# A change to a kernel

A Trainium2 kernel in raw Bass. Each change is traced through the code before it is run; then its result is given, and at the end why.

## The inputs

From the reference program:

~~~python
D_MODEL = 1024
BATCH = 1
SEQ = 256
DEPTH = 2
N_A_LAYERS = DEPTH // 2
N_B_LAYERS = DEPTH - N_A_LAYERS
RET_HEADS = 4
RET_QK_DIM = D_MODEL // RET_HEADS
RET_V_DIM = 2 * RET_QK_DIM
RET_CHUNK = 128
RET_THETA = 10000.0
RET_IN_WIDTH = 2 * RET_HEADS * RET_QK_DIM + 2 * RET_HEADS * RET_V_DIM
DIFF_HEADS = 8
DIFF_HEAD_DIM = D_MODEL // (2 * DIFF_HEADS)
DIFF_V_DIM = 2 * DIFF_HEAD_DIM
ROPE_THETA = 500000.0
ROPE_DIM = DIFF_HEAD_DIM // 4
Q_BLOCK = 128
PEER_HEADS = 8
PEER_N_KEYS = 128
PEER_N_EXPERTS = PEER_N_KEYS * PEER_N_KEYS
PEER_KEY_DIM = 256
PEER_TOPK = 16
PEER_CHUNK = 128
DN_ALPHA = (2 * DEPTH) ** 0.25
DN_BETA = (8 * DEPTH) ** -0.25
LN_EPS = 1e-5
CHUNK = 64
N_MIXERS = 2
N_MLA_LAYERS = (DEPTH + 1) // 2
N_FOX_LAYERS = DEPTH // 2
D_FF = 256 * ((8 * D_MODEL // 3 + 255) // 256)
PLE_DIM = 256
MLA_HEADS = 8
MLA_NOPE = 128
MLA_ROPE = 64
MLA_V = 128
MLA_Q_LORA = 256
MLA_KV_LORA = 128
ROPE_THETA_2 = 10000.0
FOX_HEADS = 8
FOX_HEAD_DIM = 128
IDX_DIM = 32
def setup_inputs(seed=0):
    out = dict(first_inputs(seed))
    for name, value in second_inputs(seed + 1).items():
        if name != "x":
            out[name + "_2"] = value
    for name, value in third_inputs(seed + 2).items():
        if name != "x":
            out[name + "_3"] = value
    return out
def setup_inputs(seed=0):
    import zlib
    import numpy as np
    out = dict(_drawn_inputs(seed))
    spreads = {}
    factors = {'diff_subln_g': 3.03,
     'mla_q_norm_2': 3.38,
     'mix_norm_3': 2.704,
     'conf_b_pw1_3': 3.858,
     'conf_conv_b_3': 4.665}
    for name, (base, spread) in spreads.items():
        noise = np.random.default_rng([zlib.crc32(name.encode()), seed]).standard_normal(out[name].shape)
        drawn = base * np.exp(spread * noise) if base else spread * noise
        out[name] = __import__('jax').numpy.asarray(drawn.astype(out[name].dtype))
    for name, factor in factors.items():
        out[name] = (out[name] * factor).astype(out[name].dtype)
    return out
~~~

## The kernel

This version passes the check below. Parts that the changes do not touch are left out, as marked.

~~~python
import math
from contextlib import ExitStack
import numpy as np
import concourse.bass as bass
from concourse import mybir
P = 128
SEQ = 256
TT = SEQ // P
D = 1024
KD = D // P
RING = 4
HIGHS = 3
LOWS = 2
PERIOD = 12
UNIT = 1024
PIECE = 512
D_FF = 2816
N_KEYS = 128
# ... lines 19 to 24 stand in the diff
LAM_INIT = 0.8 - 0.6 * math.exp(-0.3)
F32 = mybir.dt.float32
F32R = mybir.dt.float32r
U32 = mybir.dt.uint32
I32 = mybir.dt.int32
ACT = mybir.ActivationFunctionType
ALU = mybir.AluOpType
AX = mybir.AxisListType.X
def constant_tables():
# ... lines 34 to 60 left out
RESIDENT = ("ident", "iota", "causal", "upper", "ones", "cos_att", "sin_att", "cos_idx", "sin_idx", "inv_freq")
# ... lines 62 to 67 left out
class Counter:
    def __init__(self, sem):
        self.sem = sem
        self.planned = 0
    def reserve(self, n):
        base = self.planned
        self.planned += n
        return base
class Own:
    def __init__(self, eng, sem):
        self.eng, self.sem, self.n = eng, sem, 0
# ... lines 79 to 84 left out
class Core:
    def __init__(self, nc, ctx, dram):
        self.nc, self.ctx, self.dram = nc, ctx, dram
# ... lines 88 to 90 left out
        def sb(name, shape, dt=F32):
            return ctx.enter_context(nc.sbuf_tensor(name, shape, dt))
        self.x = sb("x", [P, TT, D])
        self.xT = (sb("xT_high", [P, KD, SEQ], F32R), sb("xT_low", [P, KD, SEQ], F32R))
        self.ring = sb("ring", [P, RING, UNIT])
        self.high = sb("high", [P, HIGHS, UNIT], F32R)
        self.low = sb("low", [P, LOWS, UNIT], F32R)
        self.arena = sb("arena", [P, 32768])
        self.scratch = sb("scratch", [P, 3 * SEQ + 512])
        self.tables = {}
        tables = constant_tables()
        tables = {name: tables[name] for name in RESIDENT}
        self.n_const = sum(v.shape[1] for v in tables.values())
        self.const = sb("const", [P, self.n_const])
        at = 0
# ... lines 106 to 110 left out
        at = 0
# ... lines 112 to 115 left out
        self.activated = sb("activated", [P, 2, SEQ])
        self.hidden = (sb("hidden_high", [P, 2, SEQ], F32R), sb("hidden_low", [P, 2, SEQ], F32R))
        self.small = sb("small", [P, 256])
# ... lines 119 to 124 left out
        self.acc = ctx.enter_context(nc.psum_tensor("acc", [P, TT, 1024], F32))
        self.bank = ctx.enter_context(nc.psum_tensor("bank", [P, 4, 512], F32))
# ... lines 127 to 129 left out
        self.units_multiplied = self.sem("units_multiplied")
        self.stage_done = self.sem("stage_done")
    def sem(self, name):
        return self.ctx.enter_context(self.nc.semaphore(name))
    def counter(self, name):
        if name not in self.counters:
            self.counters[name] = Counter(self.sem(name))
        return self.counters[name]
    def at(self, off, *dims):
        n = int(np.prod(dims))
        v = self.arena[:, off:off + n]
        return shaped(v, *dims)
    def rows_at(self, n):
        return self.arena[:, 30720 + n * D:30720 + (n + 1) * D]
    def round_unit(self, act, unit, i=0):
# ... lines 145 to 149 left out
    def take_remainder(self, eng, unit, i=0):
# ... lines 151 to 156 left out
    def unit_parts(self, unit, lo, hi):
        return self.high[:, unit % HIGHS, lo:hi], self.low[:, unit % LOWS, lo:hi]
    def take_units(self, n):
        u = self.units
        self.units += n
        return u
def shaped(v, *dims):
# ... lines 164 to 170 left out
    before, after = names[:axis - 1], names[axis - 1:]
# ... lines 172 to 176 left out
    shape = list(grown.shape)
    shape[axis] = n
    return grown.to_broadcast(shape)
def parts(pair, *cut):
    return tuple(v[cut] for v in pair)
def product(pe, out, lhsT, rhs, start, stop):
    pe.matmul(out, lhsT[0], rhs[0], start=start, stop=False)
    pe.matmul(out, lhsT[0], rhs[1], start=False, stop=False)
    return pe.matmul(out, lhsT[1], rhs[0], start=False, stop=stop)
class Stage:
    def __init__(self, core):
        self.core = core
        self.index = len(core.stages)
        core.stages.append(self)
        self.plan()
    def plan(self):
        pass
    def enter(self, eng):
        if self.index:
            eng.wait_ge(self.core.stage_done, self.index)
    def tensor(self, pe):
        pass
    def vector(self, dve, own):
        pass
    def scalar(self, act, own):
        pass
    def gpsimd(self, pool, own):
        pass
    def ready(self, pe, unit, i=0):
        pe.wait_ge(self.core.unit_ready[unit % LOWS], i * (PERIOD // LOWS) + unit // LOWS + 1)
    def round_next(self, act, n, i=0):
        self.core.round_unit(act, n + HIGHS, i)
    def remainder_next(self, dve, n, i=0):
        self.core.take_remainder(dve, n + LOWS, i)
    def weights_end(self):
        return self.unit0 + self.unit_count
    def last_remainders(self, pool, first):
        for unit in range(first, self.weights_end() + LOWS):
# ... lines 215 to 224 left out
        for unit in range(HIGHS):
            c.round_unit(act, unit)
    def gpsimd(self, pool, own):
        for unit in range(LOWS):
            self.core.take_remainder(pool, unit)
class Fetch(Stage):
    def __init__(self, core, dst, src):
        self.dst, self.src = dst, src
        super().__init__(core)
    def plan(self):
        self.loaded = self.core.counter("fetched")
        self.loaded0 = self.loaded.reserve(16)
    def gpsimd(self, pool, own):
        self.enter(pool)
        pool.dma_start(self.dst, self.src).then_inc(self.loaded.sem, 16)
    def vector(self, dve, own):
        self.enter(dve)
        dve.wait_ge(self.loaded.sem, self.loaded0 + 16)
        dve.tensor_copy(self.core.small[:, 0:1], self.core.const[:, 0:1]).then_inc(self.core.stage_done, 1)
class Transpose(Stage):
    def __init__(self, core, src, dst, chunks, gain=None):
        self.src, self.dst, self.chunks, self.gain = src, dst, chunks, gain
        super().__init__(core)
    def plan(self):
        self.groups = [(t, c0, min(4, self.chunks - c0)) for t in range(TT) for c0 in range(0, self.chunks, 4)]
        self.turned = self.core.counter("tile_transposed")
        self.turned0 = self.turned.reserve(len(self.groups))
        self.plan_copies()
# ... lines 253 to 279 left out
    def __init__(self, core, src, chunks=KD, gain=None, at=0, held=28672):
        self.held = core.at(held, 4, 512)
        super().__init__(core, src, parts(core.xT, slice(None), slice(at, at + chunks)), chunks, gain)
# ... lines 283 to 287 left out
        self.rounded = self.core.counter("transpose_rounded")
        self.rounded0 = self.rounded.reserve(n)
# ... lines 290 to 322 left out
    def __init__(self, core, src, at):
        self.src, self.dst = src, parts(core.xT, slice(None), slice(at, at + src.shape[1]))
        super().__init__(core)
    def plan(self):
        self.rounded = self.core.counter("operand_rounded")
        self.rounded0 = self.rounded.reserve(1)
    def scalar(self, act, own):
        self.enter(act)
        act.activation(self.dst[0], self.src, ACT.Copy).then_inc(self.rounded.sem, 1)
    def vector(self, dve, own):
        self.enter(dve)
        dve.wait_ge(self.rounded.sem, self.rounded0 + 1)
        dve.tensor_tensor(self.dst[1], self.src, self.dst[0].bitcast(F32), ALU.subtract).then_inc(
            self.core.stage_done, 1)
class Norm(Stage):
    def __init__(self, core, entries, kind, eps, rows=()):
        self.entries, self.kind, self.eps, self.rows = entries, kind, eps, rows
        super().__init__(core)
# ... lines 341 to 355 left out
    def scalar(self, act, own):
        c, n = self.core, len(self.entries)
        self.enter(act)
        act.wait_ge(self.measured.sem, self.measured0 + 1)
        act.activation(c.root[:, 0:n], c.power[:, 0:n], ACT.Sqrt).then_inc(self.rooted.sem, 1)
    def vector(self, dve, own):
# ... lines 362 to 391 left out
        if self.rows:
# ... lines 393 to 396 left out
            for k in range(len(self.rows)):
                row = c.rows_at(k)
                for e, (_, dst) in enumerate(self.entries):
                    last = dve.tensor_tensor(dst, dst, row, ALU.add if k else ALU.mult)
# ... lines 401 to 410 left out
class TokenMajor(Stage):
    engine = "scalar"
    def __init__(self, core, lhs, kc, widths):
        self.lhs, self.kc, self.widths = lhs, kc, widths
        super().__init__(core)
    def plan(self):
        c = self.core
        self.blocks = len(self.widths)
        self.unit_count = -(-self.kc * self.blocks // 2)
        self.unit0 = c.take_units(self.unit_count)
# ... lines 421 to 424 left out
    def tensor(self, pe):
# ... lines 426 to 428 left out
        for b, width in enumerate(self.widths):
            if b >= 2:
                pe.wait_ge(self.freed.sem, self.freed0 + b - 1)
            for k in range(self.kc):
# ... lines 433 to 437 left out
                for t in range(TT):
                    mm = product(pe, c.acc[:, t, (b % 2) * PIECE:(b % 2) * PIECE + width],
# ... lines 440 to 443 left out
    def evacuate(self, eng, own, b):
        c, width = self.core, self.widths[b]
        for t in range(TT):
            got = c.acc[:, t, (b % 2) * PIECE:(b % 2) * PIECE + width]
# ... lines 448 to 453 left out
        for unit in range(self.unit0, self.weights_end()):
# ... lines 455 to 463 left out
        for unit in range(self.unit0, self.weights_end()):
# ... lines 465 to 470 left out
    def gpsimd(self, pool, own):
        self.last_remainders(pool, max(self.weights_end(), self.unit0 + LOWS))
class Project(TokenMajor):
    def __init__(self, core, lhs, kc, widths, dst, funcs=None):
        self.dst = dst
        self.funcs = funcs or [ACT.Copy] * len(widths)
        super().__init__(core, lhs, kc, widths)
    def keep(self, act, own, b, t, got):
        return act.activation(self.dst[:, t, b * PIECE:b * PIECE + got.shape[-1]], got, self.funcs[b])
class AddTo(TokenMajor):
    engine = "vector"
    def __init__(self, core, lhs, kc, x_scale=1.0):
        self.x_scale = x_scale
        super().__init__(core, lhs, kc, [PIECE] * (D // PIECE))
    def keep(self, dve, own, b, t, got):
        x = self.core.x[:, t, b * PIECE:(b + 1) * PIECE]
        return dve.scalar_tensor_tensor(x, x, self.x_scale, got, ALU.mult, ALU.add)
class GatedAdd(TokenMajor):
    engine = "vector"
    def __init__(self, core, lhs, kc, gate, product):
        self.gate, self.product = gate, product
        super().__init__(core, lhs, kc, [PIECE] * (D // PIECE))
    def keep(self, dve, own, b, t, got):
# ... lines 494 to 498 left out
class FeatureMajor(Stage):
    def __init__(self, core, rhs, kc, chunks, dst, scales=None):
        self.rhs, self.kc, self.chunks, self.dst = rhs, kc, chunks, dst
        self.scales = scales or [1.0] * chunks
        super().__init__(core)
    def plan(self):
        c = self.core
        self.unit_count = -(-self.kc * self.chunks // 8)
        self.unit0 = c.take_units(self.unit_count)
# ... lines 508 to 511 left out
    def tensor(self, pe):
# ... lines 513 to 515 left out
        for j in range(self.chunks):
            if j >= self.slots:
                pe.wait_ge(self.freed.sem, self.freed0 + j - self.slots + 1)
            for k in range(self.kc):
# ... lines 520 to 523 left out
                mm = product(pe, self.slot(j), c.unit_parts(unit, (f % 8) * P, (f % 8 + 1) * P),
                             parts(self.rhs, slice(None), k), start=(k == 0), stop=(k == self.kc - 1))
                if f % 8 == 7 or f == pieces - 1:
                    mm.then_inc(c.units_multiplied, 1)
# ... lines 528 to 533 left out
    def scalar(self, act, own):
        c = self.core
        self.enter(act)
        for unit in range(self.unit0, self.weights_end()):
            if unit < self.weights_end() - 1:
                self.round_next(act, unit)
            for j in range(self.chunks):
                if self.last_unit(j) == unit:
                    act.wait_ge(c.units_multiplied, unit + 1)
                    act.activation(self.dst[:, j, :], self.slot(j), ACT.Copy, scale=self.scales[j]).then_inc(
                        c.stage_done if j == self.chunks - 1 else self.freed.sem, 1)
        self.round_next(act, self.weights_end() - 1)
    def vector(self, dve, own):
        self.enter(dve)
        for unit in range(self.unit0, self.weights_end() - LOWS):
            self.remainder_next(dve, unit)
# ... lines 550 to 557 stand in the diff
        c = self.core
        self.per = self.firsts + 1
        self.unit_count = self.per * self.chunks
        self.unit0 = c.take_units(self.unit_count)
        self.body = PERIOD // self.per
        assert (self.chunks - 2) % self.body == 0 and self.body % 2 == 0
        self.activated = c.counter("chunk_activated")
        self.activated0 = self.activated.reserve(self.chunks)
        self.multiplied = c.counter("hidden_multiplied")
        self.multiplied0 = self.multiplied.reserve(self.chunks)
        self.rounded = c.counter("hidden_rounded")
        self.rounded0 = self.rounded.reserve(self.chunks)
        self.hidden = c.counter("hidden_ready")
        self.hidden0 = self.hidden.reserve(self.chunks)
# ... lines 572 to 577 left out
    def tensor(self, pe):
        core = self.core
        self.enter(pe)
        def first_products(c, i=0):
            for a in range(self.firsts):
                unit = self.first_unit(c) + a
                self.ready(pe, unit, i)
                for k in range(KD):
                    mm = product(pe, self.first_bank(c, a), core.unit_parts(unit, k * P, (k + 1) * P),
                                 parts(core.xT, slice(None), k), start=(k == 0), stop=(k == KD - 1))
                mm.then_inc(core.units_multiplied, 1)
        def last_product(c, i=0):
            pe.wait_ge(self.hidden.sem, i * self.body + self.hidden0 + c + 1)
            unit = self.last_unit(c)
            self.ready(pe, unit, i)
            for t in range(TT):
                for h in range(2):
# ... lines 595 to 601 stand in the diff
        last_product(0)
        with pe.Fori(0, (self.chunks - 2) // self.body) as i:
            for c in range(1, 1 + self.body):
                first_products(c + 1, i)
                last_product(c, i)
        last_product(self.chunks - 1)
    def scalar(self, act, own):
        core = self.core
        self.enter(act)
        def firsts(c, i=0, steady=True):
            unit = self.first_unit(c)
            self.round_next(act, unit, i)
            act.wait_ge(core.units_multiplied, i * PERIOD + unit + 1)
            if steady:
                act.wait_ge(self.hidden.sem, i * self.body + self.hidden0 + c - 1)
            act.activation(core.activated[:, c % 2, :], self.first_bank(c, 0), self.func).then_inc(self.activated.sem, 1)
            for a in range(1, self.firsts):
                self.round_next(act, unit + a, i)
        firsts(0, steady=False)
        firsts(1, steady=False)
# ... lines 622 to 627 left out
    def vector(self, dve, own):
        core = self.core
        self.enter(dve)
        def hide(c, i=0, steady=True):
            unit = self.first_unit(c)
            dve.wait_ge(self.activated.sem, i * self.body + self.activated0 + c + 1)
            if self.gates is None:
                dve.wait_ge(core.units_multiplied, i * PERIOD + unit + 2)
# ... lines 636 to 638 left out
            value = core.activated[:, c % 2, :]
            dve.tensor_tensor(value, value, other, ALU.mult).then_inc(self.multiplied.sem, 1)
            dve.wait_ge(self.multiplied.sem, i * self.body + self.multiplied0 + c + 1)
            if steady:
                dve.wait_ge(core.units_multiplied, i * PERIOD + self.last_unit(c - 2) + 1)
            high, low = parts(core.hidden, slice(None), c % 2)
            dve.tensor_copy(high, value).then_inc(self.rounded.sem, 1)
            dve.wait_ge(self.rounded.sem, i * self.body + self.rounded0 + c + 1)
            dve.tensor_tensor(low, value, high.bitcast(F32), ALU.subtract).then_inc(self.hidden.sem, 1)
        def firsts(c, i=0, steady=True):
# ... lines 649 to 651 left out
        firsts(0, steady=False)
        firsts(1, steady=False)
# ... lines 654 to 658 left out
        dve.wait_ge(core.units_multiplied, self.last_unit(self.chunks - 1) + 1)
        for t in range(TT):
            x = core.x[:, t, :]
            if self.out_scale != 1.0:
                last = dve.scalar_tensor_tensor(x, core.acc[:, t, :], self.out_scale, x, ALU.mult, ALU.add)
            else:
                last = dve.scalar_tensor_tensor(x, x, self.x_scale, core.acc[:, t, :], ALU.mult, ALU.add)
            if t < TT - 1:
                own.step(last)
        last.then_inc(core.stage_done, 1)
    def gpsimd(self, pool, own):
        self.last_remainders(pool, self.weights_end() + 1)
class KeyScores(Stage):
    def __init__(self, core, queries, subkeys, src, scores):
        self.queries, self.subkeys, self.src, self.scores = queries, subkeys, src, scores
        super().__init__(core)
    def plan(self):
# ... lines 676 to 680 left out
        self.kept = c.counter("key_scores_kept")
        self.kept0 = self.kept.reserve(7)
    def gpsimd(self, pool, own):
        pool.wait_ge(self.core.stage_done, self.index - 1)
        pool.dma_start(self.subkeys, self.src).then_inc(self.loaded.sem, 16)
    def tensor(self, pe):
# ... lines 687 to 689 left out
        for g in range(8):
            t, q = g // 4, g % 4
            if g >= 4:
                pe.wait_ge(self.kept.sem, self.kept0 + g - 3)
            for j in range(4):
                mm = pe.matmul(c.bank[:, q, j * P:(j + 1) * P], self.queries[:, 4 * q + j, t * P:(t + 1) * P],
                               self.subkeys[:, 4 * q + j, :], start=True, stop=True)
            mm.then_inc(self.scored.sem, 1)
    def scalar(self, act, own):
        c = self.core
        self.enter(act)
        for g in range(8):
            t, q = g // 4, g % 4
            act.wait_ge(self.scored.sem, self.scored0 + g + 1)
# ... lines 704 to 711 stand in the diff
        self.shifted = c.counter("gates_shifted")
# ... lines 713 to 731 stand in the diff
        self.part = take(2, rows // 2, n)
        self.shift = take(rows // 2, n)
        self.gate = take(rows // 2, n)
        self.total = take(1, rows // 2)
        self.inverse = take(1, rows // 2)
    def top16(self, dve, own, values, rest, best, best_at, rows):
        for r in range(rows):
            own.step(dve.max(best[:, r, 0:8], values[:, r, :]))
        own.settle()
# ... lines 741 to 750 left out
    def vector(self, dve, own):
# ... lines 752 to 755 left out
        keys = self.keys.rearrange("p t h s n -> p (t h) s n")
# ... lines 757 to 762 left out
        dve.tensor_tensor(self.shift, self.top, self.top[:, :, 0:1].to_broadcast([P, groups, n]),
                          ALU.subtract).then_inc(self.shifted.sem, 1)
# ... lines 765 to 772 left out
        iota = c.tables["iota"][:, 0:n]
        for s in range(2):
            own.step(dve.tensor_tensor(hit, spread(self.part[:, s, :, :], 3, n),
                                       spread(spread(iota, 1, n), 1, groups), ALU.is_equal))
            own.settle()
            own.step(dve.tensor_tensor(hit, hit, spread(keys[:, :, s, :], 2, n), ALU.mult))
            own.settle()
            for t in range(TT):
                g = slice(t * PEER_HEADS, (t + 1) * PEER_HEADS)
                own.step(dve.tensor_reduce(self.routes[:, t, 1 + s, :].rearrange("p (g r) -> p g r", r=n),
# ... lines 783 to 788 stand in the diff
        own.settle()
        for t in range(TT):
            g = slice(t * PEER_HEADS, (t + 1) * PEER_HEADS)
            last = dve.tensor_tensor(self.routes[:, t, 0, :].rearrange("p (g r) -> p g r", r=n), self.gate[:, g, :],
                                     spread(self.inverse[:, 0, g], 2, n), ALU.mult)
# ... lines 794 to 859 stand in the diff
        super().__init__(core)
    def plan(self):
        self.turned = self.core.counter("second_tile_rotated")
        self.turned0 = self.turned.reserve(1)
    def part(self, eng, own, t, at):
        r = self.r
        done = []
        for view in self.views:
            heads = view.shape[2]
            one, two = view[:, t, :, 0:r], view[:, t, :, r:2 * r]
# ... lines 870 to 880 left out
    def gpsimd(self, pool, own):
        self.enter(pool)
        size = sum(4 * v.shape[2] * self.r for v in self.views)
        self.part(pool, own, 1, self.products + size).then_inc(self.turned.sem, 1)
    def vector(self, dve, own):
# ... lines 886 to 888 left out
        dve.tensor_copy(self.core.small[:, 0:1], self.core.const[:, 0:1]).then_inc(self.core.stage_done, 1)
class RetentionScores(Stage):
    HEADS, VD = 4, 512
    def __init__(self, core, qT, kT, v, decay, y, held):
        self.qT, self.kT, self.v, self.decay, self.y, self.held = qT, kT, v, decay, y, held
        super().__init__(core)
    def plan(self):
# ... lines 896 to 902 left out
        self.kept = c.counter("head_kept")
        self.kept0 = self.kept.reserve(self.HEADS - 1)
    BLOCKS = ((0, 0), (0, 1), (1, 1))
    def tensor(self, pe):
        c = self.core
        self.enter(pe)
        def score(h):
            if h >= 2:
                pe.wait_ge(self.decayed.sem, self.decayed0 + h - 1)
            for n, (j, i) in enumerate(self.BLOCKS):
                for k in range(2):
                    mm = pe.matmul(c.bank[:, h % 2, n * P:(n + 1) * P], self.kT[:, 2 * h + k, j * P:(j + 1) * P],
                                   self.qT[:, 2 * h + k, i * P:(i + 1) * P], start=(k == 0), stop=(k == 1))
            mm.then_inc(self.scored.sem, 1)
        def mix(h):
            pe.wait_ge(self.decayed.sem, self.decayed0 + h + 1)
            if h >= 1:
                pe.wait_ge(self.kept.sem, self.kept0 + h)
            for n, (j, i) in enumerate(self.BLOCKS):
                mm = pe.matmul(c.bank[:, 2 + i, :], self.held[:, h % 2, n * P:(n + 1) * P],
# ... lines 923 to 947 left out
class Multiply(Stage):
    def __init__(self, core, out, a, b):
        self.out, self.a, self.b = out, a, b
        super().__init__(core)
    def plan(self):
        self.second = self.core.counter("second_tile_multiplied")
        self.second0 = self.second.reserve(1)
    def gpsimd(self, pool, own):
        self.enter(pool)
        pool.tensor_tensor(self.out[:, 1], self.a[:, 1], self.b[:, 1], ALU.mult).then_inc(self.second.sem, 1)
# ... lines 958 to 962 left out
class Attention(Stage):
    HEADS = 8
    SPANS = ((0, P), (P, 3 * P))
    def __init__(self, core, terms, mask, scale, value, out, dv, scratch, maps=1, lam=None, row_add=None):
        self.terms, self.mask, self.scale, self.value, self.out, self.dv = terms, mask, scale, value, out, dv
        self.scratch, self.maps, self.lam, self.row_add = scratch, maps, lam, row_add
        super().__init__(core)
    def plan(self):
        c, n = self.core, self.HEADS
        self.marks = {}
        for name in ("scored", "maxed", "exped", "turned", "turned_kept", "mixed"):
            counter = c.counter("attention_" + name)
# ... lines 975 to 979 left out
        at = self.scratch
# ... lines 981 to 1117 left out
    def __init__(self, core, dst, copies):
        self.dst, self.copies = dst, copies
        super().__init__(core)
# ... lines 1121 to 1129 left out
    def __init__(self, core, neg_lam, gain, products):
        self.neg_lam, self.gain, self.products = neg_lam, gain, products
        super().__init__(core)
    def plan(self):
        c = self.core
        self.row = c.at(28928, 256)
        self.loaded, self.dotted, self.exped = (c.sem(n) for n in ("lambda_loaded", "lambda_dotted", "lambda_exped"))
# ... lines 1137 to 1162 left out
    def __init__(self, core, cos, sin, held):
        self.cos, self.sin, self.held = cos, sin, held
        super().__init__(core)
    def plan(self):
        c = self.core
        self.loaded, self.reduced = c.sem("positions_loaded"), c.sem("angles_reduced")
# ... lines 1169 to 1180 left out
        ang, turns, low, arg = (self.held[:, n, :] for n in range(4))
# ... lines 1182 to 1207 left out
    def __init__(self, core, cum, neg, pick, held):
        self.cum, self.neg, self.pick, self.held = cum, neg, pick, held
        super().__init__(core)
    def plan(self):
        c = self.core
        self.unit_count = 1
        self.unit0 = c.take_units(self.unit_count)
# ... lines 1215 to 1246 left out
        z, low, ln, logs = (self.held[:, n] for n in range(4))
# ... lines 1248 to 1271 left out
class SelectKeys(Stage):
    H = 8
    def __init__(self, core, qT, kT, w, mask, scratch):
        self.qT, self.kT, self.w, self.mask, self.scratch = qT, kT, w, mask, scratch
        super().__init__(core)
# ... lines 1277 to 1302 left out
    def vector(self, dve, own):
# ... lines 1304 to 1307 left out
        for h in range(self.H):
# ... lines 1309 to 1311 left out
            for i, (lo, hi) in enumerate(Attention.SPANS):
# ... lines 1313 to 1315 left out
                else:
                    last = dve.scalar_tensor_tensor(score, self.relu[:, h % 2, lo:hi], w, score, ALU.mult, ALU.add)
# ... lines 1318 to 1335 left out
class ShortConv(Stage):
    CH, TAPS = 4, 3
    def __init__(self, core, bcu, padded, held, out):
        self.bcu, self.padded, self.held, self.out = bcu, padded, held, out
        super().__init__(core)
# ... lines 1341 to 1357 left out
class GluConv(Stage):
    TAPS, MINE = 31, 5
    def __init__(self, core, ag, sig, padded, products, out):
        self.ag, self.sig, self.padded, self.products, self.out = ag, sig, padded, products, out
        super().__init__(core)
# ... lines 1363 to 1367 left out
    def scalar(self, act, own):
# ... lines 1369 to 1378 left out
        def multiply(n, i=0, steady=True):
# ... lines 1380 to 1383 left out
            act.activation(self.products[:, slot, ch, :], self.padded[:, self.MINE + ch, bass.ds(tap, SEQ)], ACT.Copy,
                           scale=c.col["conf_conv"][:, bass.ds(tap + (self.MINE + ch) * self.TAPS, 1)]).then_inc(
# ... lines 1386 to 1415 left out
    def gpsimd(self, pool, own):
        c, theirs = self.core, KD - self.MINE
        self.enter(pool)
        def add(n, i=0, first=False):
# ... lines 1420 to 1423 left out
            acc = self.out[:, self.MINE + ch, :]
# ... lines 1425 to 1430 left out
class TransposeSwish(Transpose):
    def __init__(self, core, src, held, gain, bias):
        self.bias = bias
        super().__init__(core, src, held, KD, gain)
    def plan_copies(self):
        assert len(self.groups) <= 4
        self.swished, self.rounded = self.core.sem("swish_ready"), self.core.sem("swish_rounded")
# ... lines 1438 to 1449 left out
    def vector(self, dve, own):
        self.enter(dve)
        high, low = self.core.xT
        for g, (t, c0, n) in enumerate(self.groups):
# ... lines 1454 to 1457 left out
            last = dve.tensor_tensor(low[cut], self.dst[cut], high[cut].bitcast(F32), ALU.subtract)
# ... lines 1459 to 1461 left out
class BackTranspose(Stage):
    def __init__(self, core, src, dst):
        self.src, self.dst = src, dst
        super().__init__(core)
    def plan(self):
        self.turned = self.core.counter("tile_transposed")
        self.turned0 = self.turned.reserve(4)
# ... lines 1469 to 1477 left out
    def vector(self, dve, own):
# ... lines 1479 to 1486 left out
        last.then_inc(c.stage_done, 1)
class AddRow(Stage):
    def __init__(self, core, row):
        self.row = row
        super().__init__(core)
    def plan(self):
        self.loaded = self.core.counter("rows_loaded")
        self.loaded0 = self.loaded.reserve(16)
    def gpsimd(self, pool, own):
        c = self.core
        self.enter(pool)
        pool.dma_start(c.rows_at(0), c.dram["rows"][self.row:self.row + 1, :].to_broadcast([P, D])).then_inc(
            self.loaded.sem, 16)
    def vector(self, dve, own):
# ... lines 1501 to 1504 left out
        dve.tensor_tensor(c.x[:, 1, :], c.x[:, 1, :], c.rows_at(0), ALU.add).then_inc(c.stage_done, 1)
class Store(Stage):
    def scalar(self, act, own):
# ... lines 1508 to 1510 left out
        act.dma_start(c.dram["out"].rearrange("(t p) d -> p t d", p=P), c.x[:, :, :]).then_inc(stored, 16)
# ... lines 1512 to 1514 left out
def post_norm(c, layer, which):
    n = 2 * layer + which
    Norm(c, rows_of(c), "ln", 1e-5, rows=(ROWS["ln_g"] + n, ROWS["ln_b"] + n))
    TransposeSplit(c, c.x)
def pre_norm(c, gain):
    y = c.at(26624, TT, D)
    Norm(c, [(c.x[:, t, :], y[:, t, :]) for t in range(TT)], "rms", 1e-6)
    TransposeSplit(c, y, gain=gain)
def peer(c, layer):
# ... lines 1524 to 1537 stand in the diff
def heads(v, n):
    return v.rearrange("p t (h d) -> p t h d", h=n)
def at_tile(ap):
    return lambda i: ap[:, i * P:(i + 1) * P]
def first_block(c):
    TransposeSplit(c, c.x)
    retention(c)
    post_norm(c, 0, 0)
    peer(c, 0)
# ... lines 1547 to 1551 left out
def retention(c):
    proj = c.at(0, TT, 6144)
    tables = c.at(30720, 2048)
# ... lines 1555 to 1591 left out
def second_block(c):
    for layer in range(2):
# ... lines 1594 to 1598 left out
        gate, gated, pT = c.at(0, TT, D), c.at(2048, TT, D), c.at(4096, 2, SEQ)
# ... lines 1600 to 1604 left out
def mla(c):
    low = c.at(0, TT, 512)
# ... lines 1607 to 1650 left out
    for layer in range(2):
# ... lines 1652 to 1691 left out
def build(nc, dram, plan=None):
    with ExitStack() as ctx:
# ... lines 1694 to 1706 left out
        def _(sp):
            def load(unit, i=0):
                if unit >= RING:
                    sp.wait_ge(c.unit_ready[unit % LOWS], i * (RING // LOWS) + (unit - RING) // LOWS + 1)
# ... lines 1711 to 1747 left out
def standing_units(w):
    k, n = w.shape
    chunks = -(-n // P)
# ... lines 1751 to 1755 left out
    return pieces.reshape(-1, 8, P, P).transpose(0, 2, 1, 3).reshape(-1, P, UNIT)
def loop_units(firsts, last):
    n = len(last)
    out = [f[0] for f in firsts]
    for c in range(n):
        if c + 1 < n:
            out += [f[c + 1] for f in firsts]
        out.append(last[c])
    return np.stack(out)
# ... lines 1765 to 1771 stand in the diff
    yield moving_units(i["ret_w_in"][0])
    yield moving_units(i["ret_w_out"][0][:D])
    yield moving_units(i["ret_w_out"][0][D:])
    yield from peer_units(i["peer_w_q"][0], i["peer_u"][0], i["peer_v"][0])
    yield moving_units(i["diff_w_q"][0])
    yield moving_units(i["kv_w"])
    yield moving_units(i["diff_w_out"][0])
    yield from peer_units(i["peer_w_q"][1], i["peer_u"][1], i["peer_v"][1])
    for layer in range(2):
# ... lines 1781 to 1800 left out
    for layer in range(2):
        gate, up, down = (i[f"ffn_w_{n}_3"][layer] for n in ("gate", "up", "down"))
# ... lines 1803 to 1830 left out
def arrays_of(i):
    tables = constant_tables()
# ... lines 1833 to 1843 left out
def kernel(**inputs):
# ... lines 1845 to 1848 left out
    dram = {n.removesuffix("_dram"): nc.dram_tensor(n, a.shape, mybir.dt.from_np(a.dtype), kind="ExternalInput").ap()
            for n, a in arrays.items()}
    dram["out"] = nc.dram_tensor("out_dram", (SEQ, D), F32, kind="ExternalOutput").ap()
# ... lines 1852 to 1855 left out
~~~

## The check

Each version is built for the chip and then run in the instruction-level simulator with its race detector on. The run must end, and the outputs must be finite and agree with the reference within bounds. A version can fail by a data race, a semaphore race, a deadlock, NaN or inf, wrong values, a read of memory that it has not written, or a refusal by the build. The simulator fills memory that was never written with NaN and refuses most reads of bytes that still belong to an earlier tile.

## Change 1, to the kernel above

~~~diff
--- before.py
+++ after.py
@@ -19,6 +19,7 @@
 TOPK = 16
 PEER_HEADS = 8
 DSA_TOPK = 64
+AHEAD = 3 * PERIOD
 NEG = -1.0e30
 MARK = -3.0e38
 DN_ALPHA = 4.0 ** 0.25
@@ -550,8 +551,8 @@
     def gpsimd(self, pool, own):
         self.last_remainders(pool, max(self.weights_end(), self.unit0 + LOWS))
 class ExpertLoop(Stage):
-    def __init__(self, core, chunks, firsts, func, x_scale, out_scale, gates=None):
-        self.chunks, self.firsts, self.func = chunks, firsts, func
+    def __init__(self, core, chunks, firsts, func, x_scale, out_scale, gates=None, begun=False):
+        self.chunks, self.firsts, self.func, self.begun = chunks, firsts, func, begun
         self.x_scale, self.out_scale, self.gates = x_scale, out_scale, gates
         super().__init__(core)
     def plan(self):
@@ -595,7 +596,7 @@
                     mm = product(pe, core.acc[:, t, h * PIECE:(h + 1) * PIECE],
                                  parts(core.hidden, slice(None), c % 2, slice(t * P, (t + 1) * P)),
                                  core.unit_parts(unit, h * PIECE, (h + 1) * PIECE),
-                                 start=(c == 0), stop=(c == self.chunks - 1))
+                                 start=(c == 0 and not self.begun), stop=(c == self.chunks - 1))
             mm.then_inc(core.units_multiplied, 1)
         first_products(0)
         first_products(1)
@@ -704,8 +705,8 @@
             act.activation(self.scores[:, t, 4 * q:4 * q + 4, :], shaped(c.bank[:, q, :], 4, P), ACT.Copy).then_inc(
                 c.stage_done if g == 7 else self.kept.sem, 1)
 class Route(Stage):
-    def __init__(self, core, scores, routes, scratch):
-        self.scores, self.routes, self.scratch = scores, routes, scratch
+    def __init__(self, core, scores, routes, scratch, store):
+        self.scores, self.routes, self.scratch, self.store = scores, routes, scratch, store
         super().__init__(core)
     def plan(self):
         c = self.core
@@ -713,19 +714,23 @@
         self.shifted0 = self.shifted.reserve(1)
         self.exped = c.counter("gates_exponentiated")
         self.exped0 = self.exped.reserve(1)
+        self.unit_count = self.ahead = self.store.shape[1]
+        self.unit0 = c.take_units(self.unit_count)
+        self.activated = c.counter("chunk_activated")
+        self.activated0 = self.activated.reserve(self.ahead)
+        rows, n = 2 * 16, TOPK
+        self.rest = c.at(0, rows, P)
+        self.sums_rest = c.at(0, rows // 2, n * n)
         at = self.scratch
-        rows, n = 2 * 16, TOPK
         def take(*dims):
             nonlocal at
             v = c.at(at, *dims)
             at += int(np.prod(dims))
             return v
-        self.rest = take(rows, P)
         self.best = take(rows, n)
         self.best_at = take(rows, n).bitcast(U32)
         self.keys = take(TT, PEER_HEADS, 2, n)
         self.sums = take(rows // 2, n * n)
-        self.sums_rest = take(rows // 2, n * n)
         self.top = take(rows // 2, n)
         self.top_at = take(rows // 2, n).bitcast(U32)
         self.part_at = take(2, rows // 2 * n).bitcast(U32)
@@ -783,6 +788,7 @@
                                            hit[:, g, :, :], AX, ALU.add))
             own.settle()
         dve.wait_ge(self.exped.sem, self.exped0 + 1)
+        dve.wait_ge(self.activated.sem, self.activated0 + self.ahead)
         own.step(dve.tensor_reduce(self.total[:, 0, :], self.gate, AX, ALU.add))
         own.settle()
         own.step(dve.reciprocal(self.inverse[:, 0, :], self.total[:, 0, :]))
@@ -794,66 +800,185 @@
             if t < TT - 1:
                 own.step(last)
         last.then_inc(c.stage_done, 1)
-    def scalar(self, act, own):
+    def tensor(self, pe):
+        c = self.core
+        self.enter(pe)
+        def first_products(n, i=0, steady=True):
+            if steady:
+                pe.wait_ge(self.activated.sem, i * PERIOD + self.activated0 + n - 3)
+            unit = self.unit0 + n
+            self.ready(pe, unit, i)
+            for k in range(KD):
+                mm = product(pe, c.bank[:, n % 4, 0:SEQ], c.unit_parts(unit, k * P, (k + 1) * P),
+                             parts(c.xT, slice(None), k), start=(k == 0), stop=(k == KD - 1))
+            mm.then_inc(c.units_multiplied, 1)
+        for n in range(PERIOD):
+            first_products(n, steady=n >= 4)
+        with pe.Fori(0, self.ahead // PERIOD - 1) as i:
+            for n in range(PERIOD, 2 * PERIOD):
+                first_products(n, i)
+    def scalar(self, act, own):
+        c = self.core
         self.enter(act)
+        with act.Fori(0, self.ahead // PERIOD) as i:
+            for n in range(PERIOD):
+                unit = self.unit0 + n
+                self.round_next(act, unit, i)
+                act.wait_ge(c.units_multiplied, i * PERIOD + unit + 1)
+                act.activation(self.store[:, bass.ds(i * PERIOD + n, 1), :].rearrange("p one t -> p (one t)"),
+                               c.bank[:, n % 4, 0:SEQ], ACT.Gelu_apprx_tanh).then_inc(self.activated.sem, 1)
         act.wait_ge(self.shifted.sem, self.shifted0 + 1)
         act.activation(self.gate, self.shift, ACT.Exp).then_inc(self.exped.sem, 1)
+    def gpsimd(self, pool, own):
+        with pool.Fori(0, self.ahead // PERIOD) as i:
+            for n in range(PERIOD):
+                self.core.take_remainder(pool, self.unit0 + n + LOWS, i)
 class SpreadGates(Stage):
-    def __init__(self, core, routesT, onehots, gates):
-        self.routesT, self.onehots, self.gates = routesT, onehots, gates
-        super().__init__(core)
-    def plan(self):
-        c = self.core
-        self.ready = c.counter("onehots_ready")
-        self.ready0 = self.ready.reserve(SEQ)
-        self.placed = c.counter("tokens_placed")
-        self.placed0 = self.placed.reserve(SEQ)
+    BATCH = 4
+    BODY = 4
+    def __init__(self, core, routesT, onehots, gates, store):
+        self.routesT, self.onehots, self.gates, self.store = routesT, onehots, gates, store
+        super().__init__(core)
+    def plan(self):
+        c = self.core
+        self.batches = n = SEQ // self.BATCH
+        self.matched = c.counter("onehots_matched")
+        self.matched0 = self.matched.reserve(n)
+        self.gated = c.counter("onehots_gated")
+        self.gated0 = self.gated.reserve(n)
+        self.placed = c.counter("batches_placed")
+        self.placed0 = self.placed.reserve(n)
         self.kept = c.counter("gates_kept")
-        self.kept0 = self.kept.reserve(SEQ // 4 - 1)
-    def vector(self, dve, own):
-        c = self.core
-        self.enter(dve)
-        iota = c.tables["iota"]
-        def token(t, i=0, steady=True):
-            at = i * 8 + t
+        self.kept0 = self.kept.reserve(n)
+        self.applied = c.counter("gates_applied")
+        self.applied0 = self.applied.reserve(n - 1)
+    def vector(self, dve, own):
+        c, n = self.core, self.BATCH
+        self.enter(dve)
+        iota = spread(c.tables["iota"], 1, n)
+        def match(b, i=0, steady=True):
             if steady:
-                dve.wait_ge(self.placed.sem, i * 8 + self.placed0 + t - 3)
-            first, second = self.onehots[t % 4]
-            dve.tensor_scalar(first, iota, self.routesT[:, 1, bass.ds(at, 1)], self.routesT[:, 0, bass.ds(at, 1)],
-                              ALU.is_equal, ALU.mult)
-            dve.tensor_scalar(second, iota, self.routesT[:, 2, bass.ds(at, 1)], None,
-                              ALU.is_equal).then_inc(self.ready.sem, 1)
-        for t in range(8):
-            token(t, steady=t >= 4)
-        with dve.Fori(0, SEQ // 8 - 1) as i:
-            for t in range(8, 16):
-                token(t, i)
+                dve.wait_ge(self.placed.sem, i * self.BODY + self.placed0 + b - 1)
+            first, second = self.onehots[b % 2]
+            at = i * (self.BODY * n) + b * n
+            for key, out in ((1, first), (2, second)):
+                keys = self.routesT[:, key, bass.ds(at, n)]
+                last = dve.tensor_tensor(out, iota, spread(keys, 2, P), ALU.is_equal)
+            last.then_inc(self.matched.sem, 1)
+        def apply(b, i=0, sem=None):
+            dve.wait_ge(self.kept.sem, i * self.BODY + self.kept0 + b + 1)
+            value = self.store[:, :, bass.ds(i * (self.BODY * n) + b * n, n)]
+            got = c.bank[:, b % 4, :].rearrange("p (t k) -> p k t", t=n)[:, 0:AHEAD, :]
+            dve.tensor_tensor(value, value, got, ALU.mult).then_inc(sem or self.applied.sem, 1)
+        match(0, steady=False)
+        match(1, steady=False)
+        match(2)
+        with dve.Fori(0, (self.batches - self.BODY) // self.BODY) as i:
+            for b in range(self.BODY):
+                match(b + 3, i)
+                apply(b, i)
+        for b in range(self.batches - self.BODY, self.batches):
+            if b + 3 < self.batches:
+                match(b + 3)
+            apply(b, sem=c.stage_done if b == self.batches - 1 else None)
     def tensor(self, pe):
-        c = self.core
+        c, n = self.core, self.BATCH
         self.enter(pe)
-        def token(t, i=0, steady=True):
-            if steady and t % 4 == 0:
-                pe.wait_ge(self.kept.sem, i * 2 + self.kept0 + t // 4 - 1)
-            pe.wait_ge(self.ready.sem, i * 8 + self.ready0 + t + 1)
-            first, second = self.onehots[t % 4]
-            pe.matmul(c.bank[:, t // 4 % 2, t % 4 * P:(t % 4 + 1) * P], first, second,
-                      start=True, stop=True).then_inc(self.placed.sem, 1)
-        for t in range(8):
-            token(t, steady=False)
-        with pe.Fori(0, SEQ // 8 - 1) as i:
-            for t in range(8, 16):
-                token(t, i)
-    def scalar(self, act, own):
-        c = self.core
+        def place(b, i=0, steady=True):
+            if steady:
+                pe.wait_ge(self.applied.sem, i * self.BODY + self.applied0 + b - 3)
+            pe.wait_ge(self.gated.sem, i * self.BODY + self.gated0 + b + 1)
+            first, second = self.onehots[b % 2]
+            for t in range(n):
+                mm = pe.matmul(c.bank[:, b % 4, t * P:(t + 1) * P], first[:, t, :], second[:, t, :].bitcast(F32),
+                               start=True, stop=True)
+            mm.then_inc(self.placed.sem, 1)
+        for b in range(self.BODY):
+            place(b, steady=False)
+        with pe.Fori(0, self.batches // self.BODY - 1) as i:
+            for b in range(self.BODY, 2 * self.BODY):
+                place(b, i)
+    def scalar(self, act, own):
+        c, n = self.core, self.BATCH
         self.enter(act)
-        def keep(g, i, at, sem):
-            act.wait_ge(self.placed.sem, i * 8 + self.placed0 + 4 * g + 4)
-            act.activation(self.gates[:, bass.ds(at, 4), :], shaped(c.bank[:, g % 2, :], 4, P), ACT.Copy).then_inc(sem, 1)
-        with act.Fori(0, SEQ // 8 - 1) as i:
-            keep(0, i, i * 8, self.kept.sem)
-            keep(1, i, i * 8 + 4, self.kept.sem)
-        keep(SEQ // 4 - 2, 0, SEQ - 8, self.kept.sem)
-        keep(SEQ // 4 - 1, 0, SEQ - 4, c.stage_done)
+        def gate(b, i=0):
+            act.wait_ge(self.matched.sem, i * self.BODY + self.matched0 + b + 1)
+            first = self.onehots[b % 2][0]
+            for t in range(n):
+                last = act.activation(first[:, t, :], first[:, t, :], ACT.Copy,
+                                      scale=self.routesT[:, 0, bass.ds(i * (self.BODY * n) + b * n + t, 1)])
+            last.then_inc(self.gated.sem, 1)
+        def keep(b, i=0):
+            act.wait_ge(self.placed.sem, i * self.BODY + self.placed0 + b + 1)
+            act.activation(self.gates[:, bass.ds(i * (self.BODY * n) + b * n, n), :],
+                           shaped(c.bank[:, b % 4, :], n, P)[:, :, AHEAD:], ACT.Copy).then_inc(self.kept.sem, 1)
+        gate(0)
+        with act.Fori(0, self.batches // self.BODY - 1) as i:
+            for b in range(self.BODY):
+                gate(b + 1, i)
+                keep(b, i)
+        for b in range(self.batches - self.BODY, self.batches):
+            if b + 1 < self.batches:
+                gate(b + 1)
+            keep(b)
+class StoredChunks(Stage):
+    def __init__(self, core, store):
+        self.store = store
+        super().__init__(core)
+    def plan(self):
+        c = self.core
+        self.unit_count = self.store.shape[1]
+        self.unit0 = c.take_units(self.unit_count)
+        self.rounded = c.counter("hidden_rounded")
+        self.rounded0 = self.rounded.reserve(self.unit_count)
+        self.hidden = c.counter("hidden_ready")
+        self.hidden0 = self.hidden.reserve(self.unit_count)
+    def tensor(self, pe):
+        core = self.core
+        self.enter(pe)
+        def last_product(c, i=0, start=False):
+            pe.wait_ge(self.hidden.sem, i * PERIOD + self.hidden0 + c + 1)
+            unit = self.unit0 + c
+            self.ready(pe, unit, i)
+            for t in range(TT):
+                for h in range(2):
+                    mm = product(pe, core.acc[:, t, h * PIECE:(h + 1) * PIECE],
+                                 parts(core.hidden, slice(None), c % 2, slice(t * P, (t + 1) * P)),
+                                 core.unit_parts(unit, h * PIECE, (h + 1) * PIECE), start=start, stop=False)
+            mm.then_inc(core.units_multiplied, 1)
+        for c in range(PERIOD):
+            last_product(c, start=(c == 0))
+        with pe.Fori(0, self.unit_count // PERIOD - 1) as i:
+            for c in range(PERIOD, 2 * PERIOD):
+                last_product(c, i)
+    def scalar(self, act, own):
+        self.enter(act)
+        with act.Fori(0, self.unit_count // PERIOD) as i:
+            for c in range(PERIOD):
+                self.round_next(act, self.unit0 + c, i)
+    def vector(self, dve, own):
+        core = self.core
+        self.enter(dve)
+        def hide(c, i=0, steady=True):
+            value = self.store[:, bass.ds(i * PERIOD + c, 1), :].rearrange("p one t -> p (one t)")
+            if steady:
+                dve.wait_ge(core.units_multiplied, i * PERIOD + self.unit0 + c - 1)
+            high, low = parts(core.hidden, slice(None), c % 2)
+            dve.tensor_copy(high, value).then_inc(self.rounded.sem, 1)
+            dve.wait_ge(self.rounded.sem, i * PERIOD + self.rounded0 + c + 1)
+            dve.tensor_tensor(low, value, high.bitcast(F32), ALU.subtract).then_inc(self.hidden.sem, 1)
+        hide(0, steady=False)
+        hide(1, steady=False)
+        with dve.Fori(0, self.unit_count // PERIOD - 1) as i:
+            for c in range(PERIOD):
+                hide(c + 2, i)
+                self.remainder_next(dve, self.unit0 + c, i)
+        for c in range(self.unit_count - PERIOD, self.unit_count):
+            if c + 2 < self.unit_count:
+                hide(c + 2)
+            self.remainder_next(dve, self.unit0 + c)
+        dve.wait_ge(core.units_multiplied, self.weights_end())
+        dve.tensor_copy(core.small[:, 0:1], core.const[:, 0:1]).then_inc(core.stage_done, 1)
 class Rotate(Stage):
     def __init__(self, core, views, r, cos, sin, products, split=None):
         self.views, self.r, self.cos, self.sin, self.products = views, r, cos, sin, products
@@ -1524,14 +1649,17 @@
     queries, scores = c.at(0, 16, SEQ), c.at(4096, TT, 16, P)
     routes = c.at(8192, TT, 3, P)
     FeatureMajor(c, c.xT, KD, 16, queries)
-    KeyScores(c, queries, c.at(30720, 16, P), c.dram["subkeysT"][layer], scores)
-    Route(c, scores, routes, 9216)
+    KeyScores(c, queries, c.at(20480, 16, P), c.dram["subkeysT"][layer], scores)
+    later = N_KEYS - AHEAD
+    gates, store = c.at(0, SEQ, later), c.at(SEQ * later, AHEAD, SEQ)
+    Route(c, scores, routes, 9216, store)
     routesT = shaped(c.scratch[:, 0:3 * SEQ], 3, SEQ)
     Transpose(c, routes.rearrange("p t s n -> p t (s n)"), routesT, 3)
-    gates = c.at(0, SEQ, N_KEYS)
-    spare = [c.activated[:, n, :] for n in range(2)] + [c.scratch[:, 768 + n * SEQ:768 + (n + 1) * SEQ] for n in range(2)]
-    SpreadGates(c, routesT, [(v[:, 0:P], v[:, P:2 * P]) for v in spare], gates)
-    ExpertLoop(c, N_KEYS, 1, ACT.Gelu_apprx_tanh, DN_ALPHA, 1.0, gates)
+    firsts = (c.activated.rearrange("p a t -> p (a t)"), c.scratch[:, 3 * SEQ:3 * SEQ + 512])
+    seconds = [v.rearrange("p a t -> p (a t)") for v in c.hidden]
+    SpreadGates(c, routesT, [(shaped(a, 4, P), shaped(b, 4, P)) for a, b in zip(firsts, seconds)], gates, store)
+    StoredChunks(c, store)
+    ExpertLoop(c, later, 1, ACT.Gelu_apprx_tanh, DN_ALPHA, 1.0, gates, begun=True)
 def swiglu(c, gain):
     pre_norm(c, gain)
     ExpertLoop(c, D_FF // P, 2, ACT.Silu, 1.0, 0.5)
@@ -1765,7 +1893,8 @@
 def peer_units(w_q, u, v):
     yield standing_units(w_q)
     first = u.reshape(N_KEYS, N_KEYS, KD, P).transpose(1, 3, 2, 0).reshape(N_KEYS, P, UNIT)
-    yield loop_units([first], v.reshape(N_KEYS, N_KEYS, D).transpose(1, 0, 2))
+    last = v.reshape(N_KEYS, N_KEYS, D).transpose(1, 0, 2)
+    yield np.concatenate([first[:AHEAD], last[:AHEAD], loop_units([first[AHEAD:]], last[AHEAD:])])
 def swiglu_units(gate, up, down):
     return loop_units([standing_units(gate), standing_units(up)], down.reshape(-1, P, D))
 def stream_of(i):
~~~

### Trace

1. The hunks in order.
- `AHEAD = 36`.
- `ExpertLoop` gains `begun`; the first `last_product` omits `start` on `acc`.
- `Route` gains `store`, 36 weight units and `chunk_activated`; `rest` and `sums_rest` move to arena 0; new PE and ACT loops on `bank[:, n % 4]` and a Pool loop of remainders; one DVE wait is added.
- `SpreadGates` is rewritten: 64 batches of 4 tokens, two one-hot slots, banks `b % 4`, counters matched, gated, placed, kept, applied.
- New `StoredChunks`: 36 products into `acc` from `store`.
- `peer`: subkeys at 20480, `gates` [256, 92] at 0, `store` [36, 256] at 23552; the second one-hots live in `c.hidden` (F32R).
- `peer_units`: new stream order.

2. Arena, in words. `store` = 256·92 = 23552 to 32768, exactly the end. Subkeys 20480..22528 lie below it. Route scratch from 9216: 512+512+512 reach 10752, `sums` 4096 reaches 14848, then 256+256+512+512+256+256+16+16 = 2080 reach 16928, below 20480. `rest` and `sums_rest` are 0..4096, over `queries`, dead after KeyScores; `scores` starts at 4096. Are `rest` and `sums_rest` live together? Their uses, and the home of `hit`, are in left-out lines. `gates` overwrites scores, routes and scratch only in SpreadGates, after Transpose; `routesT` is in `scratch`. The subkey DMA waits `stage_done >= index - 1` and runs beside FeatureMajor, which writes 0..4096 only. No overlap shows.

3. Route. PE n=4 waits `activated0 + 1`: the Gelu of chunk 0 has left bank 0. Loop i=1, n=23 (chunk 35) waits `activated0 + 32`, the reader of chunk 31, bank 3. ACT waits `units_multiplied >= i*12 + unit + 1` before reading. PE covers 12 + 2·12 = 36, ACT 3·12, Pool remainders `unit0+2 .. unit0+37`; FeatureMajor's `last_remainders` runs to `weights_end() + LOWS`, so units `unit0`, `unit0+1` are covered. PERIOD 12 divides by 4, 3 and 2, so slots repeat per trip. A cycle through Exp? ACT's loop needs PE, Pool and SP, not DVE; DVE waits `exped`, then `activated0 + 36`, both reachable. That wait also puts all `store` writes before `stage_done`. The waits inside `round_unit` and `take_remainder` are left out.

4. SpreadGates, one-hot slots. `match(2)` waits `placed0 + 1`, the matmuls of batch 0 on slot 0. Loop `match(b+3, i)` for batch B waits `placed0 + B - 1`, batch B-2, same slot; `gate(B-2)` precedes that through `gated`. `gate(B)` waits `matched0 + B + 1`; `matched` rides on the second of two DVE instructions, and the Trainium skill (PSUM — Partial Sum Buffer) states that the VectorE queue is strict FIFO; single increments after several DVE writes stand in `vector` of ExpertLoop only with `own.step`, so this is a possible flag rather than a certain one. `place` waits `gated0 + B + 1`. Trips: DVE 15 trips match 3..62, tail b=60 matches 63; ACT gates 0, 1..60, 61..63; PE 4 + 15·4 = 64.

5. SpreadGates, banks and progress. `place(4)` waits `applied0 + 1`; `apply(0)` waited `kept0 + 1`, so both readers of bank 0 are done. `keep(B)` waits `placed`, `apply(B)` waits `kept`, so ACT and DVE never read one bank together. Largest PE wait: batch 63, `applied0 + 60`; 63 increments are made, as reserved. Order: DVE m0 m1 m2 m3 a0; ACT g0 g1 k0 g2 k1. m2 needs p0 (g0, m0); m3 needs p1; a0 needs k0; p4 needs a0 and g4, g4 needs m4, which needs p2, which needs g2. No cycle.

6. Values. Bank columns are `t*128 + k`; `"p (t k) -> p k t"` with t=4 gives [128, 4], cut to 36 chunks, matching `store[:, :, ds(.., 4)]`. `keep` copies columns 36..127, 92 wide, matching `gates`. `first` is the match times gate row 0, as before. `c.activated` and the scratch tail are 512 words = [4, 128]. One PSUM input on `apply`.

7. Operand types of `place`. `second` is a view of an F32R tensor, written by `dve.tensor_tensor(out, iota, spread(keys, 2, P), ALU.is_equal)` as F32R; `hide` writes F32R from `tensor_tensor` too, and 0 and 1 round exactly. The matmul reads `second[:, t, :].bitcast(F32)` with F32 `first`, so both operands are F32, the type of the old matmul. All of `hidden` is written by DVE with an F32R output. Whether the build objects to an F32 view of an F32R tensor as moving operand, the Trainium skill does not say; this remains open.

8. Register offsets. `scale=self.routesT[:, 0, bass.ds(...)]` on ACT is the form of GluConv's scale. `spread` over a `bass.ds` slice is new; its body is mostly left out. Last offsets: ACT i=14, `gate(4)`: 224+16+3 = 243; DVE i=14, `match(6)`: 224+24 = 248..252; tail 252..256. All inside 256.

9. StoredChunks. `hide(c)` steady waits `unit0 + C - 1`, the product of chunk C-2 on the same slot: C=2 gives `unit0 + 1`. PE waits `hidden0 + C + 1`. DVE hides 0, 1, 2..25, then 26..35; remainders for `unit0 + 0..35`. The units `unit0`, `unit0+1` had theirs from Route's Pool loop. `stage_done` follows `units_multiplied >= weights_end()`. First writes to `hidden` come after SpreadGates' `stage_done`, which follows `kept` and so the last matmul.

10. Remainder hand-over to ExpertLoop. Let u be its `unit0`; DVE in StoredChunks supplies u, u+1. Do Pool and DVE interleave on `unit_ready`? SpreadGates' neighbour is Route's Pool loop, finished up to its last units: remainder `unit0+37` needs only Route's multiplications and rounding. DVE's first remainder on that parity comes after `hide(3)`, and its slot wait lies in the left-out `take_remainder`. ExpertLoop's own DVE lines 649 to 651 and 654 to 658 are left out. Earlier, Route took no units and FeatureMajor's Pool tail handed over in the same fashion.

11. Accumulation across stages. `acc` is [2, 1024]: each (t, h) is a whole bank. `start` is set at chunk 0 per bank, in the first matmul of `product`. ExpertLoop then adds without `start`; its first products go to `first_bank`, whose body is left out. The Trainium skill (PSUM — Partial Sum Buffer) says bits stay set until the next first matmul on that bank, so the sum carries. `body` = 12/2 = 6; (92 - 2) % 6 = 0. Units: 36 + 36 + 184 = 256, equal to the stream `first[:36]`, `last[:36]`, then the loop.

12. Counters. `chunk_activated`: Route reserves 36 and increments 36. `hidden_rounded`, `hidden_ready`: 36 each. `gates_kept`: 64 and 64. Route's Gelu writes `bank` after `enter`, when KeyScores' last copy has raised `stage_done`; Transpose follows the DVE wait of step 3.

13. Weighing. No certain fault appears in the printed lines. Possible ones, in order: a build refusal over the bitcast operand or the broadcast of a register slice; a same-engine flag on `matched` or `gated`. The riskiest new access is PE overwriting bank `b % 4` after two readers, closed by `pe.wait_ge(self.applied.sem, i * self.BODY + self.applied0 + b - 3)`. The forecast is a pass.

Verdict before the run: it passes the check (chance of passing: 66 in 100).

### Result

The version passed the check.

## Why change 1 passed

A near version failed with a data race:

~~~text
PsumBankConflict: PSUM bank conflict (core 0): DVE READ(bank) and the earlier Activation READ(bank) both use PSUM bank 4, partitions 0-31, and nothing orders them: the earlier instruction is Activation instruction #243 and engine DVE is only synchronized with Activation instructions through #238.
Prior Instruction I-1270 : ACT Activation out=[dt.float32@arena_set:R[Activation_tmp_1268][[32768, 128], [1, 368]]] in=[dt.float32@bank_set+36:[[2048, 128], [128, 4], [1, 92]], 0, 1, 0] func=ActivationFunctionType.Copy  update:S[gates_kept]++1
[cut]
~~~

From that version to this one:

~~~diff
--- before.py
+++ after.py
@@ -867,5 +867,5 @@
             last.then_inc(self.matched.sem, 1)
         def apply(b, i=0, sem=None):
-            dve.wait_ge(self.placed.sem, i * self.BODY + self.placed0 + b + 1)
+            dve.wait_ge(self.kept.sem, i * self.BODY + self.kept0 + b + 1)
             value = self.store[:, :, bass.ds(i * (self.BODY * n) + b * n, n)]
             got = c.bank[:, b % 4, :].rearrange("p (t k) -> p k t", t=n)[:, 0:AHEAD, :]
@@ -873,13 +873,12 @@
         match(0, steady=False)
         match(1, steady=False)
+        match(2)
         with dve.Fori(0, (self.batches - self.BODY) // self.BODY) as i:
             for b in range(self.BODY):
-                match(b + 2, i)
+                match(b + 3, i)
                 apply(b, i)
         for b in range(self.batches - self.BODY, self.batches):
-            if b + 2 < self.batches:
-                match(b + 2)
-            if b == self.batches - 1:
-                dve.wait_ge(self.kept.sem, self.kept0 + self.batches)
+            if b + 3 < self.batches:
+                match(b + 3)
             apply(b, sem=c.stage_done if b == self.batches - 1 else None)
     def tensor(self, pe):
@@ -888,5 +887,4 @@
         def place(b, i=0, steady=True):
             if steady:
-                pe.wait_ge(self.kept.sem, i * self.BODY + self.kept0 + b - 3)
                 pe.wait_ge(self.applied.sem, i * self.BODY + self.applied0 + b - 3)
             pe.wait_ge(self.gated.sem, i * self.BODY + self.gated0 + b + 1)
~~~

The weakest place is `SpreadGates`, where `c.bank[:, b % 4, :]` now has two readers. ScalarE's `keep` copies columns 36 to 127 of each token's 128, and VectorE's `apply` reads columns 0 to 35. The Trainium skill (PSUM — Partial Sum Buffer) gives the rule: two engines on one bank and quadrant at once collide, even read against read and on disjoint columns.

The line that keeps it right is `dve.wait_ge(self.kept.sem, i * self.BODY + self.kept0 + b + 1)`. It chains place(B), keep(B) and apply(B). The wait on `self.applied.sem` in `place` then holds batch B+4 until both readers have left the bank.

In the near version `apply` waited on `self.placed.sem`, as `keep` does, so one increment released both readers. The message names that pair: a DVE read of `bank` against I-1270. That instruction is a Copy from `bank_set+36` with pattern `[128, 4], [1, 92]` that raises `gates_kept`, which is `keep`. PSUM bank 4 is likely `bank[:, 0]`, after the four banks of `acc`. The skill and the message agree here. Behaviour on a chip: not run.

The trace in hindsight. Step 5 decided it: `apply(B)` waits `kept`, which is the line that the near version lacked. Step 13 named the `applied` wait as riskiest instead.

Two slips did not affect the verdict. Step 9 says "remainders for `unit0 + 0..35`", but `remainder_next` adds `LOWS`, so the units are `unit0 + 2..37`. Step 12 says "Route's Gelu writes `bank`", but the Gelu reads `bank` and writes `store`; PE's `product` writes the bank.

The pass settles, for the build and simulator only, the bitcast operand (step 7), `spread` over `bass.ds` (step 8) and the single increment on `matched` (step 4). Steps 2, 3, 8, 10 and 11 rested partly on left-out lines.

To carry over. When a change gives a PSUM bank and quadrant a second reader on another engine, check that one reader is ordered after the other's completion, for example by a wait on its semaphore. A shared wait on the matmul and disjoint columns do not keep the two apart.
